# Filler matrix products on the tensor engine during the waits of layer 0's modulation rows, pool branch and layer-norm sums

A Trainium2 kernel in raw Bass, reviewed for correctness before it was run.

## The reference

~~~python
import jax, jax.numpy as jnp
from jax import lax
import numpy as np
D_MODEL = 1024
BATCH = 1
SEQ = 512
DEPTH = 2
DEC_BATCH = 1
DEC_SEQ = 32
PAST_LEN = 1024
CHUNK = 64
N_EVEN = (DEPTH + 1) // 2
N_ODD = DEPTH // 2
D_A = D_MODEL // 2
D_B = D_MODEL // 2
CONV_A_WIDTH = 31
POOL_WINDOWS = (2, 4, 8, 16)
N_POOL_GROUPS = len(POOL_WINDOWS)
D_POOL_GROUP = D_B // N_POOL_GROUPS
POOL_BUF = max(POOL_WINDOWS) - 1
D_IN_EVEN = 2 * D_A + D_B
D_C = D_MODEL
CONV_C_WIDTH = 3
PEER_HEADS = 8
PEER_NKEYS = 128
PEER_EXPERTS = PEER_NKEYS * PEER_NKEYS
PEER_TOPK = 16
PEER_DQ = 256
PEER_DHALF = PEER_DQ // 2
PEER_BLOCK = 128
N_MOD = 6
EPS = 1e-6
kernel_name = 'hybrid_conv_pool_peer_stream_step'
def rmsnorm(x, g):
    xf = x.astype(jnp.float32)
    y = xf * lax.rsqrt(jnp.mean(xf * xf, axis=-1, keepdims=True) + EPS)
    return (y * g.astype(jnp.float32)).astype(x.dtype)
def layernorm(x, g, b):
    xf = x.astype(jnp.float32)
    mu = jnp.mean(xf, axis=-1, keepdims=True)
    var = jnp.mean(jnp.square(xf - mu), axis=-1, keepdims=True)
    y = (xf - mu) * lax.rsqrt(var + EPS)
    return (y * g.astype(jnp.float32) + b.astype(jnp.float32)).astype(x.dtype)
def depthwise_causal_conv(ext, w):
    c = ext.shape[-1]
    return lax.conv_general_dilated(ext, w[:, None, :].astype(ext.dtype), window_strides=(1,),
                                    padding='VALID', dimension_numbers=('NWC', 'WIO', 'NWC'),
                                    feature_group_count=c)
def multiscale_pool(ext, pos0, t):
    p = POOL_BUF
    xf = ext.astype(jnp.float32)
    cs = jnp.concatenate([jnp.zeros_like(xf[:, :1]), jnp.cumsum(xf, axis=1)], axis=1)
    pos = pos0 + jnp.arange(t)
    outs = []
    for gi, w in enumerate(POOL_WINDOWS):
        sl = slice(gi * D_POOL_GROUP, (gi + 1) * D_POOL_GROUP)
        s = cs[:, p + 1:p + 1 + t, sl] - cs[:, p + 1 - w:p + 1 - w + t, sl]
        cnt = jnp.minimum(w, pos + 1).astype(jnp.float32)
        outs.append(s / cnt[None, :, None])
    return jnp.concatenate(outs, axis=-1).astype(ext.dtype)
def mix_even(h, prev_a, prev_b, pos0, w_in, dw_a, db_a, ln_g, ln_b, w_pool, pool_scale, w_out):
    bsz, t, _ = h.shape
    p = h @ w_in
    a_lin, a_gate, b_in = p[..., :D_A], p[..., D_A:2 * D_A], p[..., 2 * D_A:]
    a = a_lin * jax.nn.sigmoid(a_gate)
    ext_a = jnp.concatenate([prev_a, a], axis=1)
    a_conv = depthwise_causal_conv(ext_a, dw_a) + db_a
    a_out = jax.nn.silu(layernorm(a_conv, ln_g, ln_b))
    ext_b = jnp.concatenate([prev_b, b_in], axis=1)
    pooled = (multiscale_pool(ext_b, pos0, t) - b_in).reshape(bsz, t, N_POOL_GROUPS, D_POOL_GROUP)
    b_out = jnp.einsum('btgc,gcd->btgd', pooled, w_pool).reshape(bsz, t, D_B) * pool_scale
    y = jnp.concatenate([a_out, b_out], axis=-1) @ w_out
    return y, ext_a[:, -(CONV_A_WIDTH - 1):], ext_b[:, -POOL_BUF:]
def mix_odd(h, prev_c, w_in, dw_c, w_out):
    p = h @ w_in
    bg, cg, xt = p[..., :D_C], p[..., D_C:2 * D_C], p[..., 2 * D_C:]
    ext = jnp.concatenate([prev_c, cg * xt], axis=1)
    y = (bg * depthwise_causal_conv(ext, dw_c)) @ w_out
    return y, ext[:, -(CONV_C_WIDTH - 1):]
def peer(h, wq, k1, k2, u, v):
    bsz, t, d = h.shape
    m = bsz * t
    pad = (-m) % PEER_BLOCK
    blocks = jnp.pad(h.reshape(m, d), ((0, pad), (0, 0))).reshape(-1, PEER_BLOCK, d)
    def block_fn(hb):
        q = (hb @ wq).reshape(PEER_BLOCK, PEER_HEADS, PEER_DQ)
        s1 = jnp.einsum('phd,hkd->phk', q[..., :PEER_DHALF], k1)
        s2 = jnp.einsum('phd,hkd->phk', q[..., PEER_DHALF:], k2)
        v1, i1 = lax.top_k(s1, PEER_TOPK)
        v2, i2 = lax.top_k(s2, PEER_TOPK)
        cand = (v1[..., :, None] + v2[..., None, :]).reshape(PEER_BLOCK, PEER_HEADS, PEER_TOPK * PEER_TOPK)
        cidx = (i1[..., :, None] * PEER_NKEYS + i2[..., None, :]).reshape(PEER_BLOCK, PEER_HEADS, PEER_TOPK * PEER_TOPK)
        sc, sel = lax.top_k(cand, PEER_TOPK)
        eidx = jnp.take_along_axis(cidx, sel, axis=-1)
        g = jax.nn.softmax(sc.astype(jnp.float32), axis=-1).astype(hb.dtype)
        act = jax.nn.gelu(jnp.einsum('phkd,pd->phk', u[eidx], hb))
        return jnp.einsum('phk,phkd->pd', g * act, v[eidx])
    out = lax.map(block_fn, blocks).reshape(-1, d)[:m]
    return out.reshape(bsz, t, d)
def run_trunk(x, c, prev_a, prev_b, prev_c, pos0, norm_mix_g, norm_ffn_g, w_ada, b_ada,
              w_in_even, dw_a, db_a, ln_a_g, ln_a_b, w_pool, pool_scale, w_out_even,
              w_in_odd, dw_c, w_out_odd, peer_wq, peer_k1, peer_k2, peer_u, peer_v, final_g):
    new_a, new_b, new_c = [], [], []
    c_act = jax.nn.silu(c)
    for l in range(DEPTH):
        mod = c_act @ w_ada[l] + b_ada[l]
        sh1, sc1, g1, sh2, sc2, g2 = [mm[:, None, :] for mm in jnp.split(mod, N_MOD, axis=-1)]
        h = rmsnorm(x, norm_mix_g[l]) * (1 + sc1) + sh1
        i = l // 2
        if l % 2 == 0:
            y, sa, sb = mix_even(h, prev_a[i], prev_b[i], pos0, w_in_even[i], dw_a[i], db_a[i],
                                 ln_a_g[i], ln_a_b[i], w_pool[i], pool_scale[i], w_out_even[i])
            new_a.append(sa)
            new_b.append(sb)
        else:
            y, scc = mix_odd(h, prev_c[i], w_in_odd[i], dw_c[i], w_out_odd[i])
            new_c.append(scc)
        x = x + g1 * y
        h = rmsnorm(x, norm_ffn_g[l]) * (1 + sc2) + sh2
        x = x + g2 * peer(h, peer_wq[l], peer_k1[l], peer_k2[l], peer_u[l], peer_v[l])
    return rmsnorm(x, final_g), jnp.stack(new_a), jnp.stack(new_b), jnp.stack(new_c)
def setup_inputs(seed: int = 0) -> dict:
    key = jax.random.key(seed)
    ks = jax.random.split(key, 32)
    f32 = jnp.float32
    def nrm(k, shape, scale):
        return jax.random.normal(k, shape, f32) * scale
    return {
        'x_prompt': nrm(ks[0], (BATCH, SEQ, D_MODEL), 1.0),
        'x_sample': nrm(ks[1], (DEC_BATCH, DEC_SEQ, D_MODEL), 1.0),
        'state_conv_a': nrm(ks[2], (N_EVEN, DEC_BATCH, CONV_A_WIDTH - 1, D_A), 0.5),
        'state_pool_b': nrm(ks[3], (N_EVEN, DEC_BATCH, POOL_BUF, D_B), 0.5),
        'state_conv_c': nrm(ks[4], (N_ODD, DEC_BATCH, CONV_C_WIDTH - 1, D_C), 0.5),
        'c_prompt': nrm(ks[5], (BATCH, D_MODEL), 1.0),
        'c_sample': nrm(ks[6], (DEC_BATCH, D_MODEL), 1.0),
        'norm_mix_g': 1.0 + nrm(ks[7], (DEPTH, D_MODEL), 0.05),
        'norm_ffn_g': 1.0 + nrm(ks[8], (DEPTH, D_MODEL), 0.05),
        'w_ada': nrm(ks[9], (DEPTH, D_MODEL, N_MOD * D_MODEL), 0.5 * D_MODEL ** -0.5),
        'b_ada': nrm(ks[10], (DEPTH, N_MOD * D_MODEL), 0.02),
        'w_in_even': nrm(ks[11], (N_EVEN, D_MODEL, D_IN_EVEN), D_MODEL ** -0.5),
        'dw_a': nrm(ks[12], (N_EVEN, CONV_A_WIDTH, D_A), CONV_A_WIDTH ** -0.5),
        'db_a': nrm(ks[13], (N_EVEN, D_A), 0.02),
        'ln_a_g': 1.0 + nrm(ks[14], (N_EVEN, D_A), 0.05),
        'ln_a_b': nrm(ks[15], (N_EVEN, D_A), 0.02),
        'w_pool': nrm(ks[16], (N_EVEN, N_POOL_GROUPS, D_POOL_GROUP, D_POOL_GROUP), D_POOL_GROUP ** -0.5),
        'pool_scale': 1.0 + nrm(ks[17], (N_EVEN, D_B), 0.1),
        'w_out_even': nrm(ks[18], (N_EVEN, D_A + D_B, D_MODEL), (D_A + D_B) ** -0.5),
        'w_in_odd': nrm(ks[19], (N_ODD, D_MODEL, 3 * D_C), D_MODEL ** -0.5),
        'dw_c': nrm(ks[20], (N_ODD, CONV_C_WIDTH, D_C), CONV_C_WIDTH ** -0.5),
        'w_out_odd': nrm(ks[21], (N_ODD, D_C, D_MODEL), D_C ** -0.5),
        'peer_wq': nrm(ks[22], (DEPTH, D_MODEL, PEER_HEADS * PEER_DQ), D_MODEL ** -0.5),
        'peer_k1': nrm(ks[23], (DEPTH, PEER_HEADS, PEER_NKEYS, PEER_DHALF), PEER_DHALF ** -0.5),
        'peer_k2': nrm(ks[24], (DEPTH, PEER_HEADS, PEER_NKEYS, PEER_DHALF), PEER_DHALF ** -0.5),
        'peer_u': nrm(ks[25], (DEPTH, PEER_EXPERTS, D_MODEL), D_MODEL ** -0.5),
        'peer_v': nrm(ks[26], (DEPTH, PEER_EXPERTS, D_MODEL), PEER_HEADS ** -0.5),
        'final_g': 1.0 + nrm(ks[27], (D_MODEL,), 0.05),
    }
def reference(x_prompt, x_sample, state_conv_a, state_pool_b, state_conv_c, c_prompt, c_sample,
              norm_mix_g, norm_ffn_g, w_ada, b_ada, w_in_even, dw_a, db_a, ln_a_g, ln_a_b,
              w_pool, pool_scale, w_out_even, w_in_odd, dw_c, w_out_odd,
              peer_wq, peer_k1, peer_k2, peer_u, peer_v, final_g):
    bp = x_prompt.shape[0]
    dt = x_prompt.dtype
    zero_a = jnp.zeros((N_EVEN, bp, CONV_A_WIDTH - 1, D_A), dt)
    zero_b = jnp.zeros((N_EVEN, bp, POOL_BUF, D_B), dt)
    zero_c = jnp.zeros((N_ODD, bp, CONV_C_WIDTH - 1, D_C), dt)
    y_prompt, pa_a, pa_b, pa_c = run_trunk(
        x_prompt, c_prompt, zero_a, zero_b, zero_c, 0, norm_mix_g, norm_ffn_g, w_ada, b_ada,
        w_in_even, dw_a, db_a, ln_a_g, ln_a_b, w_pool, pool_scale, w_out_even,
        w_in_odd, dw_c, w_out_odd, peer_wq, peer_k1, peer_k2, peer_u, peer_v, final_g)
    y_sample, sa_a, sa_b, sa_c = run_trunk(
        x_sample, c_sample, state_conv_a, state_pool_b, state_conv_c, PAST_LEN, norm_mix_g, norm_ffn_g,
        w_ada, b_ada, w_in_even, dw_a, db_a, ln_a_g, ln_a_b, w_pool, pool_scale, w_out_even,
        w_in_odd, dw_c, w_out_odd, peer_wq, peer_k1, peer_k2, peer_u, peer_v, final_g)
    return (y_prompt, y_sample, pa_a, pa_b, pa_c, sa_a, sa_b, sa_c)
_drawn_inputs = setup_inputs
def setup_inputs(seed=0):
    import zlib
    import numpy as np
    out = dict(_drawn_inputs(seed))
    spreads = {}
    factors = {'state_pool_b': 4.306,
     'db_a': 6.307,
     'ln_a_g': 4.324,
     'ln_a_b': 7.647,
     'norm_ffn_g': 3.044}
    for name, (base, spread) in spreads.items():
        noise = np.random.default_rng([zlib.crc32(name.encode()), seed]).standard_normal(out[name].shape)
        drawn = base * np.exp(spread * noise) if base else spread * noise
        out[name] = __import__('jax').numpy.asarray(drawn.astype(out[name].dtype))
    for name, factor in factors.items():
        out[name] = (out[name] * factor).astype(out[name].dtype)
    return out
~~~

## The kernel before

This version passed the check below.

Parts that the change does not touch are left out, as marked.

~~~python
from contextlib import ExitStack, contextmanager
import numpy as np
import concourse.bass as bass
from concourse import mybir
ALU = mybir.AluOpType
ACT = mybir.ActivationFunctionType
AX = mybir.AxisListType
F32 = mybir.dt.float32
F16 = mybir.dt.float16
U32 = mybir.dt.uint32
P = 128
D = 1024
KD = D // P
LAYERS = 2
NP_, NS_ = 512, 32
T = NP_ + NS_
HALF = T // 2
DA = 512
KA = DA // P
WA, WC = 31, 3
WINDOWS = (2, 4, 8, 16)
PB = max(WINDOWS) - 1
HEADS, NKEYS, TOPK = 8, 128, 16
NQ = 2 * HEADS
EPS = 1e-6
NEG = float(np.float32(-3.0e38))
SLOT = 4096
RING = 4
PAIRS = 4
U_SCALE, W_SCALE = 32.0, 16.0
GROUPS = NKEYS // 4
BODIES = GROUPS // 2
AHEAD = GROUPS
SUB = 8
BATCH = 2 * SUB
QBUF = 4
SAMPLE = 4
ROUTE = (SAMPLE, 0, 1, 2, 3)
SPAN = {SAMPLE: 4, 0: 7, 1: 7, 2: 6, 3: 6}
TILE_BATCHES = {t: (NS_ if t == SAMPLE else P) // BATCH for t in ROUTE}
NBATCH = sum(TILE_BATCHES.values())
ADA_SLOTS, IN_SLOTS, OUT_SLOTS, Q_SLOTS = 12, (3, 6), 2, 4
BEFORE = ((5, 4), (5 + GROUPS + 6, 4 + GROUPS + 6))
EARLY = 4
FIRST_SLOTS = (0, 2, 1, 3)
TURNS = 2 * ADA_SLOTS // 4 + 1
SOLO = 7
WARM = 18
LEAD = (0, 1, 2, 4, 5)
BETWEEN = (3, 6, 7, 8, 9, 10, 11)
FREE_FROM, LAST_FREE = 9, 14
CORNER = max(WINDOWS)
ODD_ORDER = (2, 3, 4, 5, 0, 1)
EA_PAD, EB_PAD, EC_PAD = WA - 1, PB, WC - 1
EA_W, EB_W, EC_W = T + 2 * EA_PAD, T + 2 * EB_PAD, T + 2 * EC_PAD
VECTORS = [("norm_mix_g", LAYERS * KD), ("norm_ffn_g", LAYERS * KD), ("b_ada", LAYERS * 6 * KD), ("db_a", KA),
           ("ln_a_g", KA), ("ln_a_b", KA), ("pool_scale", KA), ("final_g", KD), ("dw_a", KA * WA),
           ("dw_c", KD * WC), ("c", KD * 2)]
VEC_AT = {}
VEC_N = 0
# ... lines 61 to 124 left out
BLOCK_AT, GATE_AT, TURN_AT, U_USES = _u_phase()
FIRST_BATCH = {}
for _t in ROUTE:
    FIRST_BATCH[_t] = sum(TILE_BATCHES[x] for x in ROUTE[:ROUTE.index(_t)])
TURN_NO = {_t: ROUTE.index(_t) + 1 for _t in ROUTE}
# ... lines 130 to 141 left out
QUERY_AT, SCORE_AT = _query_phase()
def place(u):
    return u % (PAIRS - 1) if u < FIRST_USES else u % PAIRS
def ada_group(s):
    return (s % 2, s // 2, 2) if s < EARLY else (s // 4 + 1, s % 4, 4)
def rows_by(turn):
    return 2 * (turn + 1) if turn < 2 else 4 * turn
def ada_buffer(s):
    if s < EARLY:
        return FIRST_SLOTS.index(s), None
    i = s - EARLY
    if i in (2, 3):
        return 2 + i, None
# ... lines 155 to 159 left out
CHUNK_AT = {c: 1 + n for n, c in enumerate(LEAD + BETWEEN)}
POOL_AT = 1 + len(CHUNK_AT)
FIRST_USES = POOL_AT + KA
# ... lines 163 to 184 left out
RESIDUAL, Q_ACT, U_USE, U_ACT = _schedule()
def build(nc, xT, vectors, state_a, state_b, state_c, w_pool, keys, whole_w, split_w, U, V,
          out_y, out_ap, out_as, out_bp, out_bs, out_cp, out_cs, gates_dram, act_dram, x_dram):
    with ExitStack() as ctx:
        def sb(name, shape, dt=F32):
            return ctx.enter_context(nc.sbuf_tensor(name, shape, dt))
        def sem(name):
            return ctx.enter_context(nc.semaphore(name))
        X = sb("X", [P, KD, T])
        H = sb("H", [P, KD, T])
        ACCF = sb("ACC", [P, KD * T])
        ACC = ACCF[:, :].rearrange("p (k t) -> p k t", k=KD)
# ... lines 197 to 200 left out
        wpool = sb("wpool", [P, KA, P])
        ones = sb("ones", [P, P])
        ident = sb("ident", [P, P])
        iota = sb("iota", [P, TOPK])
# ... lines 205 to 210 left out
        def part(at, *shape, dt=F32):
# ... lines 212 to 214 left out
            if dt is not F32:
                v = v.bitcast(dt)
            names = "abcd"[:len(shape)]
            if len(shape) > 1:
                sizes = {k: s for k, s in zip(names, shape)}
                v = v.rearrange(f"p ({' '.join(names)}) -> p {' '.join(names)}", **sizes)
# ... lines 221 to 230 left out
        EA = part(0, KA, EA_W)
        EB = part(2416, KA, EB_W)
        CONV = part(4712, KA, EB_W)
        YC = part(7008, KA, T)
        SQ = part(9184, KA, T)
        SG = part(11360, 2, T)
        PT = part(12448, 2, KA, EB_W)
        ada_at = [part(7008, SLOT), part(12448, SLOT), ring[:, 1, :], ring[:, 3, :],
                  H[:, :, :].rearrange("p k t -> p (k t)")[:, 0:SLOT], ring[:, 1, :], ring[:, 0, :]]
        BG = part(0, KD, T)
        EC = part(4352, KD, EC_W)
        YO = part(13120, KD, EC_W)
        S = part(0, 4, NQ, NKEYS)
        S5 = part(8192, 4, NKEYS)
        QT = part(8704, QBUF, T)
        ZT = part(8704 + QBUF * T, 4, NKEYS)
        QS = part(8704 + QBUF * T + 4 * NKEYS, NQ, NS_)
# ... lines 248 to 251 left out
        CAND = part(0, HEADS, TOPK * TOPK)
        ZAP = part(2048, HEADS, TOPK * TOPK)
        PICK = part(4096, P, TOPK)
        PLACE = part(6144, 2, P, dt=U32)
        PLF = part(6400, 2, P)
        HOT = arena[:, 8704:14848].bitcast(F16).rearrange("p (s a b n w) -> p s a b n w", s=2, a=3, b=SUB, n=P)
        E2, G1 = HOT[:, :, 0, :, :, :], HOT[:, :, 1:3, :, :, :]
        IT = arena[:, 17024:17152].bitcast(F16).rearrange("p (j t) -> p j t", j=2)
        GS = arena[:, 17152:17280].bitcast(F16).rearrange("p (s t) -> p s t", s=2)
        GT = part(17280, P)
        small = stat[:, :, :].rearrange("p a t -> p (a t)")
        IF = small[:, 0:256].rearrange("p (h j k) -> p h j k", h=HEADS, j=2)
        C8 = small[:, 256:384].rearrange("p (h k) -> p h k", h=HEADS)
        ZS = small[:, 384:392]
        RZ = small[:, 392:400]
        GG = small[:, 400:528].rearrange("p (h k) -> p h k", h=HEADS)
        P8 = small[:, 528:656].bitcast(U32).rearrange("p (h k) -> p h k", h=HEADS)
        KEYS = small[:, 656:912].rearrange("p (j n) -> p j n", j=2)
        stage = ACCF[:, 0:4096].rearrange("p (s g t e) -> p s g t e", s=2, g=BODIES, t=BATCH)
        HM = [a.bitcast(F16).rearrange("p (s k t) -> p s k t", s=2, k=KD) for a in (ACCF[:, :], part(8768, KD * T))]
        H16 = X[:, :, :].rearrange("p k t -> p (k t)").bitcast(F16).rearrange("p (k b s t) -> p k b s t", k=KD, b=2, s=2)
        ahead = H[:, :, :].rearrange("p (a j) t -> p a j t", a=2)
        AB = part(0, 2, 4, T)
        GB = arena[:, 4352:4352 + 2 * T * 8]
        WT = part(13056, 2 * 4 * T).bitcast(F16).rearrange("p (g s j t) -> p g s j t", g=2, s=2, j=4)
        raw = [ring[:, i, :] for i in range(2)]
        parts = [ring[:, 2 + i, :].bitcast(F16).rearrange("p (s n) -> p s n", s=2) for i in range(2)]
        PS = ctx.enter_context(nc.psum_tensor("PS", [P, PAIRS, 1024], F32))
        vec_in, x_in, state_in, pool_in, keys_in = (sem(x) for x in "vec_in x_in state_in pool_in keys_in".split())
        mm_done = sem("mm_done")
        act_read = sem("act_read")
        dve_read = sem("dve_read")
# ... lines 284 to 289 left out
        x_ready, sq_ready, std_ready, xn_ready, h_ready = (sem(x) for x in "x_ready sq_ready std_ready xn_ready h_ready".split())
        glu_ready, conv_ready, centered, ln_sig, z_ready = (
            sem(x) for x in "glu_ready conv_ready centered ln_sig z_ready".split())
        shifted, exped, gates_ready = sem("shifted"), sem("exped"), sem("gates_ready")
        hot_ready, keys_found = sem("hot_ready"), sem("keys_found")
# ... lines 295 to 307 left out
        SEG = ((0, NP_, 0), (NP_, T, 1))
        mod_at = {"sh1": 0, "sc1": 1, "g1": 2, "sh2": 3, "sc2": 4, "g2": 5}
        CONSTS = 5
        COLS = (slice(0, HALF), slice(HALF, T))
        HALF_SEG = (((0, HALF, 0),), ((HALF, NP_, 0), (NP_, T, 1)))
        PIECES = tuple((h, a, b, s) for h in range(2) for a, b, s in HALF_SEG[h])
        PASSES = ((0, 0), (0, 1), (1, 0))
        def ps(u, n=T):
            return PS[:, place(u), 0:n]
        def ps_halves(u):
            return PS[:, place(u), :].rearrange("p (b c) -> p b c", b=2)[:, :, 0:HALF]
        def ps_piece(u, h, a, b):
            return ps_halves(u)[:, h, a - h * HALF:b - h * HALF]
        block = ctx.enter_context(nc.Block())
        @block.sync
        def _(sp):
# ... lines 324 to 338 left out
            for l in range(LAYERS):
                if l == 0:
# ... lines 341 to 345 left out
                    load_raw(1, split_w[1], None)
                    load_ada(EARLY)
                    load_ada(EARLY + 1)
                    load_raw(0, split_w[2], 1)
                    sp.wait_ge(hm_split, KD)
                    load_ada(EARLY + 2)
                    sp.wait_ge(split[1], 1)
                    for s in range(EARLY + 3, EARLY + LAST_FREE):
                        if s == EARLY + FREE_FROM:
                            sp.wait_ge(split[0], 2)
                        load_ada(s)
                    sp.wait_ge(rows_done, 15 + 1)
                    load_raw(1, whole_w[2 * ADA_SLOTS + 1], None)
                    load_ada(EARLY + LAST_FREE)
                    sp.wait_ge(rows_done, 17 + 1)
                    load_raw(0, whole_w[2 * ADA_SLOTS], None)
                    for s in range(EARLY + LAST_FREE + 1, 2 * ADA_SLOTS):
                        load_ada(s)
                    for lane in range(2):
# ... lines 365 to 421 left out
                for lane in range(2):
                    sp.wait_ge(act_stored[lane], 16 * (l + 1) * BODIES)
                sp.wait_ge(mm_done, U_USE[l] + U_USES)
                sp.dma_start(X[:, :, :].rearrange("p k t -> p (k t)"), x_dram).then_inc(x_back, 16)
                def next_g(body):
# ... lines 427 to 453 left out
        def _(pe):
            w, wts, lanes = Walk(), Count(2), (Count(), Count())
            last = [None] * PAIRS
            ada_arrived = [0] * 7
            def begin(reader):
# ... lines 459 to 469 left out
            def from_turn_before(reader):
                count = w.act if reader == "act" else w.dve
                for i in range(PAIRS):
                    last[(w.use.n + i) % PAIRS] = (reader, count.at(i - PAIRS + 1))
            def project(u, i, h, ks, start, stop, ready=None):
                for k in ks:
# ... lines 476 to 493 left out
            def project_chunk(l, lane, c):
                u = begin("act" if l == 0 or KD <= c < 2 * KD else "dve")
                chunk_part(u, l, lane, c, range(KD)).then_inc(mm_done, 1)
            def split_ready(lane):
                lanes[lane].n += 1
                pe.wait_ge(split[lane], lanes[lane].at())
            def column_sums(u, src, ks, chunks, semaphore, value, gap=0):
                for k in ks:
                    pe.wait_ge(semaphore, value + k)
                    for a, b, s in SEG:
                        mm = pe.matmul(ps(u)[:, a:b], ones[:, :], src[:, k, a + s * gap:b + s * gap],
                                       start=(k == 0), stop=(k == chunks - 1))
                return mm
            def half_sums(norm, h, u):
                chunks = KD if norm % 2 else 2
                for k in range(chunks):
                    if norm % 2 == 0:
                        pe.wait_ge(squares_added, norm + h + 1)
                    elif k % 2 == 0:
                        pe.wait_ge(half_sq, 4 * (2 * norm + h) + k // 2 + 1)
                    mm = pe.matmul(ps_halves(u)[:, 0, :], ones[:, :], H[:, k, COLS[h]], start=(k == 0), stop=(k == chunks - 1))
                mm.then_inc(mm_done, 1)
            def second_half(l):
                for i in range(4):
                    project(begin("dve"), i, 1, range(KD), True, True).then_inc(mm_done, 1)
                    if i == 0:
                        half_sums(2 * l, 0, begin("dve"))
            def ada_rows(s):
                b, r, n = ada_group(s)
                i, _ = ada_buffer(s)
                ada_arrived[i] += 1
                if r == 0 and b:
                    pe.wait_ge(rows_read, b)
                pe.wait_ge(ada_in[i], 16 * ada_arrived[i])
                for k in range(KD):
                    at = k % 4 * 32
                    mm = pe.matmul(PS[at:at + 32, PAIRS - 1, 0:512], cact[:, k, 6 - 2 * r:38 - 2 * r],
                                   ada_at[i][:, k * 512:(k + 1) * 512], start=(r == 0 and k < 4), stop=(r == n - 1 and k >= 4))
                mm.then_inc(rows_done, 1)
            def ada_turn(b):
                if b:
                    pe.wait_ge(turn_read, b)
                pe.wait_ge(rows_read, b + 1)
                for m in range(4):
                    mm = pe.matmul(PS[:, PAIRS - 1, 512 + 8 * m:520 + 8 * m], mod_rows[:, b % 2, m * P:(m + 1) * P], pick_row,
                                   start=True, stop=True)
                mm.then_inc(turn_done, 1)
            def pool_branch(g):
                u = begin("dve")
                for a, b, s in SEG:
                    o = EB_PAD * (1 + s)
                    mm = pe.matmul(ps(u)[:, a:b], wpool[:, g, :], PT[:, g % 2, g, a + o:b + o], start=True, stop=True)
                mm.then_inc(mm_done, 1)
            def first_pair(norm, i, h, of):
                u = begin("act")
                for k in range(KD):
                    if i == 0:
                        pe.wait_ge(h_split, (2 * norm + h) * KD + k + 1)
                    for c in range(2):
                        at = k * 512 + (2 * i + c) * P
                        for n, (pw, ph) in enumerate(PASSES):
                            mm = pe.matmul(ps_halves(u)[:, c, :], parts[0][:, pw, at:at + P], of(ph, k),
                                           start=(k == n == 0), stop=(k == KD - 1 and n == 2))
                mm.then_inc(mm_done, 1)
            def first_slot(norm, of):
                split_ready(0)
                for i, h in ((0, 0), (1, 0), (0, 1), (1, 1)):
                    first_pair(norm, i, h, lambda ph, k: of(h, ph, k))
                    if (i, h) == (0, 0):
                        half_sums(norm, 1, begin("dve"))
            def queries(l):
                first_slot(2 * l, lambda h, ph, k: H16[:, k, h, ph, :])
                pe.wait_ge(keys_in, 16 * (l + 1))
                for c in range(2):
                    scores(l, c)
                for c in range(4, NQ):
                    lane = c // 4 % 2
                    if c % 4 == 0:
                        split_ready(lane)
                    u = begin("act")
                    for k in range(KD):
                        for n, (pw, ph) in enumerate(PASSES):
                            for half in range(2):
                                mm = pe.matmul(ps_halves(u)[:, half, :], parts[lane][:, pw, k * 512 + c % 4 * P:k * 512 + (c % 4 + 1) * P],
                                               H16[:, k, half, ph, :], start=(k == n == 0), stop=(k == KD - 1 and n == 2))
                    mm.then_inc(mm_done, 1)
                    scores(l, c - 2)
                for c in range(NQ - 2, NQ):
                    scores(l, c)
                sample_scores(l)
            def scores(l, c):
                u = begin("act")
                pe.wait_ge(act_read, Q_ACT[l] + QUERY_AT[c] + 1)
                for t in range(4):
                    mm = pe.matmul(PS[:, place(u), t * P:(t + 1) * P], QT[:, c % QBUF, t * P:(t + 1) * P], keyT[:, c, :],
                                   start=True, stop=True)
                mm.then_inc(mm_done, 1)
            def sample_scores(l):
                u = begin("act")
                pe.wait_ge(act_read, Q_ACT[l] + QUERY_AT[NQ - 1] + 1)
                for x in range(4):
                    for g in range(4):
                        c, at = 4 * g + x, g * NS_
                        mm = pe.matmul(PS[at:at + NS_, place(u), x * NKEYS:(x + 1) * NKEYS], QS[:, c, :], keyT[:, c, :],
                                       start=True, stop=True)
                mm.then_inc(mm_done, 1)
            def u_block(lane, j):
                u = begin("act")
                for k in range(KD):
                    for n, (pu, ph) in enumerate(PASSES):
                        for half in range(2):
                            mm = pe.matmul(ps_halves(u)[:, half, :], parts[lane][:, pu, k * 512 + j * P:k * 512 + (j + 1) * P],
                                           H16[:, k, half, ph, :],
                                           start=(k == n == 0), stop=(k == KD - 1 and n == 2))
                mm.then_inc(mm_done, 1)
            def turn_picks(n, sample):
                u = begin("act")
                pe.wait_ge(keys_found, n)
                pe.wait_ge(gates_ready, n)
                if sample:
                    for g in range(4):
                        at = g * NS_
                        for j in range(2):
                            pe.matmul(PS[at:at + NS_, place(u), j * P:j * P + NS_], KEYS[:, j, 0:NS_], ident[:, at:at + NS_],
                                      start=True, stop=True)
                        mm = pe.matmul(PS[at:at + NS_, place(u), 2 * P:2 * P + NS_], GG[:, 0:2, :].rearrange("p h k -> p (h k)"),
                                       ident[:, at:at + NS_], start=True, stop=True)
                else:
                    for j in range(2):
                        pe.transpose(ps(u)[:, j * P:(j + 1) * P], KEYS[:, j, :], ident[:, :])
                    mm = pe.transpose(ps(u)[:, 2 * P:3 * P], GG.rearrange("p h k -> p (h k)"), ident[:, :])
                mm.then_inc(mm_done, 1)
            def gate_step(buf, half):
                u = begin("act")
                for i in range(SUB):
                    b, e = 4 * half + i // 2, i % 2
                    for n in range(2):
                        mm = pe.matmul(ps(u, 1024)[:, i * P:(i + 1) * P], E2[:, buf, b, :, e], G1[:, buf, n, b, :, e],
                                       start=(n == 0), stop=(n == 1))
                mm.then_inc(mm_done, 1)
            def v_group(lane, grp):
                pe.wait_ge(split[lane], lanes[lane].at(1))
                for c in range(KD):
                    u = begin("dve")
                    for j in range(4):
                        if c == 0:
                            pe.wait_ge(w_ready, wts.at(j + 1))
                        for n, (pv, pw) in enumerate(PASSES):
                            for half in range(2):
                                mm = pe.matmul(ps_halves(u)[:, half, :], parts[lane][:, pv, j * D + c * P:j * D + (c + 1) * P],
                                               WT[:, grp, pw, j, half * HALF:(half + 1) * HALF],
                                               start=(j == n == 0), stop=(j == 3 and n == 2))
                    mm.then_inc(mm_done, 1)
                wts.n += 4
                lanes[lane].n += 1
            def last_v_group(l):
                split_ready(1)
                def pair(u, i, h):
                    for j in range(4):
                        if i == h == 0:
                            pe.wait_ge(w_ready, wts.at(j + 1))
                        for c in range(2):
                            at = j * D + (2 * i + c) * P
                            for n, (pv, pw) in enumerate(PASSES):
                                mm = pe.matmul(ps_halves(u)[:, c, :], parts[1][:, pv, at:at + P], WT[:, 1, pw, j, COLS[h]],
                                               start=(j == n == 0), stop=(j == 3 and n == 2))
                    mm.then_inc(mm_done, 1)
                for i in range(4):
                    pair(begin("dve"), i, 0)
                pair(begin("dve"), 0, 1)
                half_sums(2 * l + 1, 0, begin("dve"))
                for i in range(1, 3):
                    pair(begin("dve"), i, 1)
                pair(begin("dve"), 3, 1)
                if l + 1 == LAYERS:
                    half_sums(2 * l + 1, 1, begin("dve"))
                wts.n += 4
            for l in range(LAYERS):
                if l == 0:
                    pe.wait_ge(consts_made, 1)
                    for _ in range(WARM):
                        pe.matmul(PS[:, PAIRS - 1, 0:P], ones[:, :], ones[:, :], start=True, stop=True)
                    pe.wait_ge(consts_made, CONSTS)
                    pe.wait_ge(cact_ready, 3)
                    column_sums(begin("dve"), H, range(KD), KD, sq_ready, 1).then_inc(mm_done, 1)
                    for s in FIRST_SLOTS[0:2]:
                        ada_rows(s)
                    ada_turn(0)
                    ada_rows(FIRST_SLOTS[2])
                    lead = [begin("act") for _ in LEAD[0:3]]
                    pe.wait_ge(early_split, 1)
                    chunk_part(lead[0], 0, 0, LEAD[0], range(KD // 2), lambda k: pe.wait_ge(hm_split, k + 1))
                    ada_rows(FIRST_SLOTS[3])
                    chunk_part(lead[1], 0, 0, LEAD[1], range(KD // 2))
                    ada_turn(1)
                    chunk_part(lead[2], 0, 0, LEAD[2], range(KD // 2))
                    split_ready(0)
                    for u, c in zip(lead, LEAD):
                        chunk_part(u, 0, 0, c, range(KD // 2, KD), lambda k: pe.wait_ge(hm_split, k + 1)).then_inc(mm_done, 1)
                    split_ready(1)
                    for c in LEAD[3:]:
                        project_chunk(0, 1, c)
                    for n, c in enumerate(BETWEEN):
                        ada_rows(EARLY + 2 * n)
                        ada_rows(EARLY + 2 * n + 1)
                        if c == 8:
                            split_ready(0)
                        project_chunk(0, c // 4 % 2, c)
                        if n % 2:
                            ada_turn(n // 2 + 2)
                    for s in range(EARLY + 2 * len(BETWEEN), 20):
                        ada_rows(s)
                    ada_rows(20)
                    ada_turn(5)
                    pe.wait_ge(pool_in, 16)
                    pe.wait_ge(pooled, 1)
                    for g in range(KA - 1):
                        pool_branch(g)
                    ada_rows(21)
                    pool_branch(KA - 1)
                    ada_rows(22)
                    ada_rows(23)
                    ada_turn(6)
                    u_sum, u_sq, u0, u1 = (begin("dve") for _ in range(4))
                    column_sums(u_sum, CONV, range(KA), KA, conv_ready, 1, EA_PAD).then_inc(mm_done, 1)
                    column_sums(u_sq, SQ, range(KA), KA, sq_ready, KD + 1).then_inc(mm_done, 1)
                    pe.wait_ge(turn_read, TURNS)
                    split_ready(0)
                    pe.wait_ge(dve_read, 1 + KA)
                    project(u0, 0, 0, range(KA, KD), True, False)
                    project(u1, 1, 0, range(KA, KD), True, False)
                    split_ready(1)
                    u2 = begin("dve")
                    project(u2, 2, 0, range(KA, KD), True, False)
                    u3 = begin("dve")
                    project(u3, 3, 0, range(KA, KD), True, False)
                    for i, u in enumerate((u0, u1, u2, u3)):
                        project(u, i, 0, range(KA), False, True, lambda k: pe.wait_ge(z_ready, k + 1)).then_inc(mm_done, 1)
                else:
                    first_slot(1, lambda h, ph, k: HM[1][:, ph, k, COLS[h]])
                    for i, slot in enumerate(ODD_ORDER):
                        if i:
                            split_ready(i % 2)
                            for c in range(4 * slot, 4 * slot + 4):
                                project_chunk(1, i % 2, c)
                    for i in range(4):
                        if i % 2 == 0:
                            split_ready(i // 2)
                        project(begin("dve"), i, 0, range(KD), True, True,
                                lambda k: pe.wait_ge(z_ready, KA + k + 1)).then_inc(mm_done, 1)
                second_half(l)
                queries(l)
                m = 0
                for tile in ROUTE:
                    for i in range(SPAN[tile]):
                        lane = m % 2
                        pe.wait_ge(split[lane], lanes[lane].at(1))
                        for j in range(4):
                            u_block(lane, j)
                            if j == 0 and i == turn_group(tile):
                                turn_picks(l * len(ROUTE) + TURN_NO[tile], tile == SAMPLE)
                            for s in gate_steps(tile, i, j):
                                if s % 2 == 0:
                                    pe.wait_ge(hot_ready, l * NBATCH + FIRST_BATCH[tile] + s // 2 + 1)
                                gate_step((FIRST_BATCH[tile] + s // 2) % 2, s % 2)
                        lanes[lane].n += 1
                        m += 1
                for m in range(GROUPS - 2, GROUPS):
                    lane = m % 2
                    pe.wait_ge(split[lane], lanes[lane].at(1))
# ... lines 764 to 775 left out
        def _(act):
            w, lanes = Walk(), (Count(), Count())
            def next_use():
                act.wait_ge(mm_done, w.use.at(1))
                return w.take("act")
            def squares(src, dst, chunks, semaphore, value):
# ... lines 782 to 804 left out
            def high(lane, scale):
                lanes[lane].n += 1
                act.wait_ge(raw_in[lane], lanes[lane].at() * 16)
                act.wait_ge(mm_done, w.use.at())
                act.activation(parts[lane][:, 0, :], raw[lane], ACT.Copy, scale=scale).then_inc(high_made[lane], 1)
            def store_state(dst, src):
                act.dma_start(dst, src).then_inc(state_out, 16)
            act.dma_start(EA[:, :, EA_PAD + NP_:2 * EA_PAD + NP_], state_a).then_inc(state_in, 16)
            act.dma_start(EB[:, :, EB_PAD + NP_:2 * EB_PAD + NP_], state_b).then_inc(state_in, 16)
            act.dma_start(wpool[:, :, :], w_pool).then_inc(pool_in, 16)
# ... lines 815 to 817 left out
            def take_rows(b):
                act.wait_ge(rows_done, rows_by(b))
                act.copy(mod_rows[:, b % 2, :], PS[:, PAIRS - 1, 0:512]).then_inc(rows_read, 1)
            def take_turn(b):
                act.wait_ge(turn_done, b + 1)
                if b < 2:
                    act.copy(mod[:, 0, 0:16, :].rearrange("p (r h m) s -> p m r h s", r=2, h=2)[:, :, :, b, :],
                             PS[:, PAIRS - 1, 512:544].rearrange("p (m r s) -> p m r s", m=4, r=4)[:, :, 0:2, :]).then_inc(turn_read, 1)
                    return
                l, at = (b - 1) // 3, (b - 1) % 3 * 16
                act.copy(mod[:, l, at:at + 16, :].rearrange("p (r m) s -> p m r s", r=4),
                         PS[:, PAIRS - 1, 512:544].rearrange("p (m r s) -> p m r s", m=4, r=4)).then_inc(turn_read, 1)
            def take_chunk(c):
                u = next_use()
                g = c % 4
                if 4 <= c < 8:
# ... lines 834 to 837 left out
                    return
                dst, pad = (EA, EA_PAD) if c < 4 else (EB, EB_PAD)
                for h, a, b, s in PIECES:
                    ins = act.activation(dst[:, g, a + pad * (1 + s):b + pad * (1 + s)], ps_piece(u, h, a, b), ACT.Copy,
                                         scale=1.0 / U_SCALE)
                ins.then_inc(act_read, 1)
            def take_pool(g):
                act.wait_ge(mm_done, w.use.at(1))
                u = w.take("dve")
                act.activation(Z16[:, 0, KA + g, :], ps(u), ACT.Identity, scale=vecs("pool_scale")[:, g:g + 1]).then_inc(z_high, 1)
# ... lines 848 to 850 left out
            for l in range(LAYERS):
# ... lines 852 to 878 left out
                if l == 0:
                    act.wait_ge(consts_made, CONSTS)
                    act.wait_ge(state_in, 32)
                    for c in LEAD:
                        take_chunk(c)
                    for n, c in enumerate(BETWEEN):
                        if n % 2:
                            take_rows(n // 2 + 2)
# ... lines 887 to 899 left out
                    act.wait_ge(glu_ready, KA)
                    store_state(out_ap, EA[:, :, NP_:NP_ + EA_PAD])
                    store_state(out_as, EA[:, :, EA_W - EA_PAD:EA_W])
                    act.wait_ge(act_read, w.act.at())
                    store_state(out_bp, EB[:, :, NP_:NP_ + EB_PAD])
# ... lines 905 to 968 left out
                def take_scores(c):
                    u = next_use()
                    act.copy(S[:, :, c, :], PS[:, place(u), 0:512].rearrange("p (t n) -> p t n", t=4)).then_inc(act_read, 1)
                take_pair(0, 0)
                modulate_half(2 * l, 1)
# ... lines 974 to 989 left out
                u = next_use()
                act.copy(S5, PS[:, place(u), 0:512].rearrange("p (x n) -> p x n", x=4)).then_inc(act_read, 1)
                def gelu(dst):
                    u = next_use()
# ... lines 994 to 1012 left out
                for tile in ROUTE:
                    for i in range(SPAN[tile]):
                        room(m)
                        for j in range(4):
# ... lines 1017 to 1019 left out
                            if (i, j) == ((1, 0) if tile == SAMPLE else (2, 1)):
                                act.wait_ge(shifted, l * len(ROUTE) + TURN_NO[tile])
                                act.activation(GG, GG, ACT.Exp).then_inc(exped, 1)
                            for s in gate_steps(tile, i, j):
# ... lines 1024 to 1053 left out
        def _(pool):
            steps = 0
            def link(ins):
# ... lines 1057 to 1059 left out
                pool.wait_ge(pool_step, steps)
            pool.memset(ones[:, :], 1.0).then_inc(consts_made, 1)
            link(pool.memset(ident[:, :], 0.0))
            pool.affine_select(out=ident[:, :], in_=ident[:, :], compare_op=ALU.not_equal, fill=1.0, base=0,
                               pattern=[[-1, P]], channel_multiplier=1).then_inc(consts_made, 1)
            pool.iota(iota[:, :], [[1, TOPK]], base=0, channel_multiplier=0,
                      allow_small_or_imprecise_dtypes=True)
            pool.iota(pairs[:, :, :], [[1, P], [0, 2]], base=0, channel_multiplier=0,
                      allow_small_or_imprecise_dtypes=True).then_inc(consts_made, 1)
            for g, wnd in enumerate(WINDOWS):
                pool.memset(inv_count[:, g, wnd - 1:CORNER], 1.0 / wnd)
                for i in range(WINDOWS[g - 1] - 1 if g else 0, wnd - 1):
                    ins = pool.memset(inv_count[:, g:KA, i:i + 1], 1.0 / (i + 1))
            link(ins)
            pool.memset(EA[:, :, 0:EA_PAD], 0.0).then_inc(consts_made, 1)
            pool.memset(EB[:, :, 0:EB_PAD], 0.0).then_inc(consts_made, 1)
            for l in range(LAYERS):
# ... lines 1077 to 1084 left out
        def _(dve):
            w, step, lanes, wf = Walk(), Count(), (Count(), Count()), Count()
            carried = [0]
            def next_use():
                dve.wait_ge(mm_done, w.use.at(1))
                return w.take("dve")
            def link(ins):
# ... lines 1092 to 1171 left out
            for l in range(LAYERS):
# ... lines 1173 to 1216 left out
                if l == 0:
                    w.take("act", POOL_AT - 1)
                    def glu(c):
                        dve.wait_ge(act_read, max(CHUNK_AT[c], CHUNK_AT[4 + c]))
                        for a, b, s in SEG:
                            o = EA_PAD * (1 + s)
                            ins = dve.tensor_tensor(EA[:, c, a + o:b + o], EA[:, c, a + o:b + o], SG[:, c % 2, a:b], ALU.mult)
                        ins.then_inc(glu_ready, 1)
                    def pool_windows():
# ... lines 1226 to 1243 left out
                        ins.then_inc(pooled, 1)
                    wide = T + EA_PAD
                    done = [0] * KA
                    def conv_tap(c, i):
# ... lines 1248 to 1251 left out
                        if i == 0:
                            ins = dve.tensor_scalar(CONV[:, c, :], EA[:, c, 0:wide], tap, vecs("db_a")[:, c:c + 1],
                                                    ALU.mult, ALU.add)
                        else:
                            dve.wait_ge(dve_step, done[c])
                            ins = dve.scalar_tensor_tensor(out=CONV[:, c, :], in0=EA[:, c, i:i + wide], scalar=tap,
                                                           in1=CONV[:, c, :], op0=ALU.mult, op1=ALU.add)
                        if i < WA - 1:
# ... lines 1260 to 1262 left out
                        else:
                            ins.then_inc(conv_ready, 1)
                    for n in range(2 * WA + SOLO):
                        if n < 2 * WA:
# ... lines 1267 to 1280 left out
                        if n == 56:
                            low(0, 1.0)
                    dve.wait_ge(conv_ready, KA)
                    u = next_use()
                    for k in range(KA):
# ... lines 1286 to 1430 left out
                def normalize(tile, n):
                    dve.wait_ge(exped, l * len(ROUTE) + TURN_NO[tile])
                    link(dve.tensor_reduce(ZS[:, 0:n], GG[:, 0:n, :], AX.X, ALU.add))
                    link(dve.reciprocal(RZ[:, 0:n], ZS[:, 0:n]))
                    dve.tensor_tensor(GG[:, 0:n, :], GG[:, 0:n, :], RZ[:, 0:n].unsqueeze(2).to_broadcast([P, n, TOPK]),
                                      ALU.mult).then_inc(gates_ready, 1)
                def hot(tile, b):
                    n = FIRST_BATCH[tile] + b
                    if n >= 2:
                        before = [(t, n - 2 - FIRST_BATCH[t]) for t in ROUTE if 0 <= n - 2 - FIRST_BATCH[t] < TILE_BATCHES[t]][0]
                        dve.wait_ge(mm_done, u_base + GATE_AT[before[0], 2 * before[1] + 1] + 1)
                    buf = n % 2
                    def of(values):
# ... lines 1444 to 1498 left out
                def add_and_prepare(body, lane):
                    done = w.use.at()
                    for c in range(KD):
# ... lines 1502 to 1504 left out
                        if c in (1, 3, 5, 6):
                            j = (1, 3, 5, 6).index(c)
                            if j == 0:
                                dve.wait_ge(act_in[lane], act_turn(body, lane))
                                dve.wait_ge(g_in, (body + (1 - lane)) * 16 + 16 * (l * BODIES + 1))
                                dve.wait_ge(mm_done, done)
                            weigh(AB[:, lane, j, :], gates_of(body + (1 - lane))[:, :, 4 * lane + j], lane, j)
                def add_pair(i, h):
# ... lines 1513 to 1568 left out
def kernel(**inputs):
# ... lines 1570 to 1615 left out
    args = [nc.dram_tensor(k, v.shape, F32, kind="ExternalInput").ap() for k, v in arrays.items()]
    args += [nc.dram_tensor(k, shape, F32, kind="ExternalOutput").ap() for k, shape in outs.items()]
    scratch = {"gates_dram": (P, BODIES, T, 8), "act_dram": (P, AHEAD, 4 * T), "x_dram": (P, KD * T)}
    args += [nc.dram_tensor(k, shape, F32, kind="Internal").ap() for k, shape in scratch.items()]
# ... lines 1620 to 1628 left out
~~~

## The change

The tensor engine has gaps in layer 0: it waits for the last modulation weight slots to arrive and for the depthwise convolution to finish. The change fills those gaps with counted 128x128 products of `ones`, so that the array's clock does not fall back before the projections that follow. The products go to columns 640:768 of the last PSUM pair, which nothing reads. The layer-norm column sum is split before its last chunk so that filler can run during that wait too.

~~~diff
--- before.py
+++ after.py
@@ -537,8 +537,11 @@
                 for m in range(4):
                     mm = pe.matmul(PS[:, PAIRS - 1, 512 + 8 * m:520 + 8 * m], mod_rows[:, b % 2, m * P:(m + 1) * P], pick_row,
                                    start=True, stop=True)
                 mm.then_inc(turn_done, 1)
+            def idle_products(n):
+                for _ in range(n):
+                    pe.matmul(PS[:, PAIRS - 1, 640:640 + P], ones[:, :], ones[:, :], start=True, stop=True)
             def pool_branch(g):
                 u = begin("dve")
                 for a, b, s in SEG:
                     o = EB_PAD * (1 + s)
@@ -700,10 +703,12 @@
                             split_ready(0)
                         project_chunk(0, c // 4 % 2, c)
                         if n % 2:
                             ada_turn(n // 2 + 2)
-                    for s in range(EARLY + 2 * len(BETWEEN), 20):
-                        ada_rows(s)
+                    ada_rows(18)
+                    idle_products(30)
+                    ada_rows(19)
+                    idle_products(8)
                     ada_rows(20)
                     ada_turn(5)
                     pe.wait_ge(pool_in, 16)
                     pe.wait_ge(pooled, 1)
@@ -711,12 +716,16 @@
                         pool_branch(g)
                     ada_rows(21)
                     pool_branch(KA - 1)
                     ada_rows(22)
+                    idle_products(13)
                     ada_rows(23)
                     ada_turn(6)
                     u_sum, u_sq, u0, u1 = (begin("dve") for _ in range(4))
-                    column_sums(u_sum, CONV, range(KA), KA, conv_ready, 1, EA_PAD).then_inc(mm_done, 1)
+                    column_sums(u_sum, CONV, range(KA - 1), KA, conv_ready, 1, EA_PAD)
+                    idle_products(8)
+                    column_sums(u_sum, CONV, range(KA - 1, KA), KA, conv_ready, 1, EA_PAD).then_inc(mm_done, 1)
+                    idle_products(10)
                     column_sums(u_sq, SQ, range(KA), KA, sq_ready, KD + 1).then_inc(mm_done, 1)
                     pe.wait_ge(turn_read, TURNS)
                     split_ready(0)
                     pe.wait_ge(dve_read, 1 + KA)
~~~

## The check

The check is the build for the chip, then a run in the instruction-level simulator with its race detector on. The run must end, and the outputs must be finite and agree with the reference within bounds. The ways it can end:

A. it passes
B. a data race: two accesses to the same memory (SBUF, PSUM or DRAM) that nothing orders, a PSUM bank conflict among them
C. a semaphore race: a wait that different increments can meet, or an increment or clear that is not ordered with a wait and can change what the wait sees
D. deadlock or hang: instructions wait on each other for ever, whether the build finds the cycle, the simulator stops, or the run times out
E. NaN or inf turns up in an output or on the way
F. wrong values: finite, but they differ from the reference by more than the check allows
G. a read of memory that was never written or still holds another tile's data, or an access out of bounds
H. the build refuses the kernel: no space, an operand or instruction that the hardware rules do not allow, or a check of the builder such as low-precision accumulation
I. the chip stops the program with an error

## The review, before the run

**Where the filler lands.** `PS` is [128, 4, 1024] fp32, so each pair is two 2 KiB banks. `PS[:, PAIRS - 1, 640:640 + P]` is columns 128:256 of bank 7. The modulation rows accumulate in `PS[at:at + 32, PAIRS - 1, 0:512]`, which is bank 6. The turned rows are at `512 + 8 * m`, columns 0:32 of bank 7. The filler therefore shares bank 7, on all four quadrants, with the data that ACT reads in `take_turn`.

**Accumulation bits, safe.** `start=True` clears bits in bank 7 only. The open row group (`start=(r == 0 and k < 4)`) is in bank 6. The products in `ada_turn` are single-matmul groups, so clearing their bits loses no data. `u_sum` is use 17, in pair 1, so filler between its third and fourth chunk does not disturb its sum.

**Pair reuse, safe by bytes.** `POOL_AT` is 13 and `FIRST_USES` is 17. Uses 0 to 16 go to pairs 0 to 2. Uses 17 to 20 (`u_sum`, `u_sq`, `u0`, `u1`) go to pairs 1, 2, 3 and 0. `u0` takes pair 3, but its first product follows all the filler in PE order and starts a fresh group.

**Split column sum, safe.** `range(KA - 1)` and then `range(KA - 1, KA)` keep `start` at k=0 and `stop` at k=3. The waits are still `conv_ready` 1 to 4. There is still one `mm_done` increment, on the last product. The new `ada_rows(18)`, `(19)`, `(20)` sequence makes the same calls as the old loop plus the old line.

**Operands, deadlock, numerics, safe.** `ones` is covered by the wait for `CONSTS`. Filler neither waits nor increments, so no count moves and no wait cycle appears. Its result is finite and is never read.

**Filler against ACT's read of bank 7, doubtful.** `take_turn(b)` copies `PS[:, PAIRS - 1, 512:544]` and increments `turn_read`. After `ada_turn(0)`, each PE write to bank 7 used to follow `pe.wait_ge(turn_read, b)` or `pe.wait_ge(turn_read, TURNS)`. `idle_products` has no such wait.

- `idle_products(30)` follows `ada_rows(18)`. The last turn issued is `ada_turn(4)`, so safety needs `turn_read >= 5`. PE has waited only for 4.
- `ada_rows(16)` waits `rows_read >= 5`, which comes from `take_rows(4)`. `ada_turn(4)` itself needs that count, so it precedes `take_turn(4)`.
- The chunk with n=6 is use 12 in pair 0, and the pair's previous occupant is use 9, the n=3 chunk. Its release comes before `take_turn(4)` in ACT's order.
- `ada_rows(18)` waits only for a load; the visible wait before that load is on `rows_done`, a PE count. No visible line closes this edge. The 8 products after `ada_rows(19)` are in the same position.
- `idle_products(13)` after `ada_rows(22)` may be covered: `pool_branch(3)` reuses the pair of `pool_branch(0)`, whose release may imply that `take_turn(5)` is done. The ACT order is hidden.
- The groups of 8 and 10 follow `ada_turn(6)`. They need `turn_read >= 7`, but `pe.wait_ge(turn_read, TURNS)` comes after them.

The columns are disjoint. The Trainium skill's page "PSUM — Partial Sum Buffer" says that two engines on one bank and quadrant collide even at different columns, and that the guard must be by bank. A detector that orders PSUM accesses by bank reports the matmul against ACT's copy, however far apart they run. A detector that compares bytes, or only real overlap in time, would probably stay silent: ACT's copy of 32 columns is short, and about two row slots and a chunk separate `ada_turn(4)` from the first filler.

**Least trust:** the first `idle_products(30)`, against `take_turn(4)` on bank 7. The same fault recurs ahead of the `TURNS` wait.

Chances: A 42%, B 51%, C 1%, D 1%, E 0.5%, F 1.5%, G 1%, H 1.5%, I 0.5%.

Forecast: B

## The result

The version failed with a data race.

~~~text
PsumBankConflict: PSUM bank conflict (core 0): PE WRITE(PS) and the earlier Activation READ(PS) both use PSUM bank 7, partitions 0-31, and nothing orders them: the earlier instruction is Activation instruction #68 and engine PE is only synchronized with Activation instructions through #64. Two engines may not access one 2048-byte PSUM bank within the same 32-partition quadrant at the same time, reads included and whether or not their bytes overlap (here partitions 0-127 on Activation and 0-127 on PE): the bank is one single-ported RAM per partition and the hardware does not arbitrate. On trn2 the NEFF runs to completion and NRT reports TRAINIUM_NC_ERROR_TYPE_PSUM_COLLISION (NRT_EXEC_COMPLETED_WITH_ERR, code 1004), a colliding read can return corrupted data and a colliding Activation or DVE write is mostly dropped; measured for every pairing of a PE write, an Activation read or write and a DVE read or write in one block, clean across quadrants and across banks. Order the two with a semaphore wait, or put them on different banks. (neuron-cc's scheduler fences such pairs, in a pass concourse does not run; Tile serializes the accesses to each PSUM bank.)
Prior Instruction I-22674 : ACT TensorCopy wait:S[turn_done]>=5 out=[dt.float32@mod_set+96:[[192, 128], [2, 4], [8, 4], [1, 2]]] in=[dt.float32@PS_set+3584:[[4096, 128], [1, 32]]]  update:S[turn_read]++1
Current Instruction I-1612 :  PE Matmult out=[dt.float32@PS_set+3712:[[4096, 128], [1, 128]]] in=[dt.float32@ones_set:[[128, 128], [1, 128]], dt.float32@ones_set:[[128, 128], [1, 128]]] start_tensor_calc=True stop_tensor_calc=True tile_size=(128, 128) tile_position=(0, 0) 
~~~

## The repair

A later version passed the same check. Against the failing version:

~~~diff
--- before.py
+++ after.py
@@ -532,19 +532,20 @@
                 mm.then_inc(rows_done, 1)
             def ada_turn(b):
                 if b:
                     pe.wait_ge(turn_read, b)
                 pe.wait_ge(rows_read, b + 1)
                 for m in range(4):
                     mm = pe.matmul(PS[:, PAIRS - 1, 512 + 8 * m:520 + 8 * m], mod_rows[:, b % 2, m * P:(m + 1) * P], pick_row,
                                    start=True, stop=True)
                 mm.then_inc(turn_done, 1)
-            def idle_products(n):
+            def idle_products(n, turns):
+                pe.wait_ge(turn_read, turns)
                 for _ in range(n):
                     pe.matmul(PS[:, PAIRS - 1, 640:640 + P], ones[:, :], ones[:, :], start=True, stop=True)
             def pool_branch(g):
                 u = begin("dve")
                 for a, b, s in SEG:
                     o = EB_PAD * (1 + s)
                     mm = pe.matmul(ps(u)[:, a:b], wpool[:, g, :], PT[:, g % 2, g, a + o:b + o], start=True, stop=True)
                 mm.then_inc(mm_done, 1)
             def first_pair(norm, i, h, of):
@@ -699,38 +700,38 @@
                     for n, c in enumerate(BETWEEN):
                         ada_rows(EARLY + 2 * n)
                         ada_rows(EARLY + 2 * n + 1)
                         if c == 8:
                             split_ready(0)
                         project_chunk(0, c // 4 % 2, c)
                         if n % 2:
                             ada_turn(n // 2 + 2)
                     ada_rows(18)
-                    idle_products(30)
+                    idle_products(30, 5)
                     ada_rows(19)
-                    idle_products(8)
+                    idle_products(8, 5)
                     ada_rows(20)
                     ada_turn(5)
                     pe.wait_ge(pool_in, 16)
                     pe.wait_ge(pooled, 1)
                     for g in range(KA - 1):
                         pool_branch(g)
                     ada_rows(21)
                     pool_branch(KA - 1)
                     ada_rows(22)
-                    idle_products(13)
+                    idle_products(13, 6)
                     ada_rows(23)
                     ada_turn(6)
                     u_sum, u_sq, u0, u1 = (begin("dve") for _ in range(4))
                     column_sums(u_sum, CONV, range(KA - 1), KA, conv_ready, 1, EA_PAD)
-                    idle_products(8)
+                    idle_products(8, 7)
                     column_sums(u_sum, CONV, range(KA - 1, KA), KA, conv_ready, 1, EA_PAD).then_inc(mm_done, 1)
-                    idle_products(10)
+                    idle_products(10, 7)
                     column_sums(u_sq, SQ, range(KA), KA, sq_ready, KD + 1).then_inc(mm_done, 1)
                     pe.wait_ge(turn_read, TURNS)
                     split_ready(0)
                     pe.wait_ge(dve_read, 1 + KA)
                     project(u0, 0, 0, range(KA, KD), True, False)
                     project(u1, 1, 0, range(KA, KD), True, False)
                     split_ready(1)
                     u2 = begin("dve")
                     project(u2, 2, 0, range(KA, KD), True, False)
~~~

## Why

**The two accesses.** The tool names an Activation copy that waits on `turn_done` 5 and reads `PS_set+3584`. `take_turn(b)` waits with `act.wait_ge(turn_done, b + 1)`, so b is 4. The output agrees: `mod_set+96` is the start of layer 1, and b=4 gives l=1, at=0. The address 3584 is 3*1024+512, so the copy reads `PS[:, PAIRS - 1, 512:544]`. The matmul writes at 3712 = 3*1024+640, with `ones` as both operands. That is `pe.matmul(PS[:, PAIRS - 1, 640:640 + P], ones[:, :], ones[:, :], start=True, stop=True)`. Both lie in the second half of pair 3, which is bank 7.

**Why nothing orders them.** `take_turn(4)` raises `turn_read` to 5 when its copy completes. In code order on PE:

- `ada_turn(4)` follows the n=5 chunk. It waits for `turn_read` 4 and `rows_read` 5, writes the turned rows and raises `turn_done` to 5, which releases the copy.
- `ada_rows(16)` waits for `rows_read` 5, which `ada_turn(4)` already required. `take_rows(4)` supplies it and cannot vouch for the later copy.
- `ada_rows(17)`, the n=6 chunk and `ada_rows(18)` follow. Slots 17 and 18 have r of 1 and 2, so they wait only for their loads. Whatever the n=6 chunk waits for on Activation, the tool's count puts it no later than #64.
- `idle_products(30)` then writes bank 7 with no wait of its own.

The first `wait_ge` of PE on `turn_read` 5 is in `ada_turn(5)`, later in the code. The tool says the same in numbers: the copy is Activation instruction #68 and PE is synchronized only through #64. The columns are disjoint, but the check counts the whole bank.

The reported matmul must come before `ada_turn(5)`, so it belongs to the group of 30 or to the first group of 8. The message does not say which. The group of 30 comes first, and between the two groups PE waits only for the load in `ada_rows(19)`.

**The repair.** `pe.wait_ge(turn_read, turns)` at the head of `idle_products` is the cure. The semaphore is raised by the copy itself, so each filler starts only after the last issued turn has been read. The counts match the turns issued so far:

- Before the groups of 30 and 8, turns 0 to 4 have been issued, so 5.
- Before the group of 13, `ada_turn(5)` has been added, so 6.
- After `ada_turn(6)`, 7, which equals `TURNS` = 2*12//4+1.

The next copy in the other direction was already safe. It waits for `turn_done`, which PE raises after the filler in program order. This is real ordering on the shared bank and not a way round the detector. The later version passed with it.

The repeated counts on the second call with 5 and the second call with 7 add no ordering beyond the call before them. The split column sum and the unrolled `ada_rows` calls were kept unchanged in the passing version, so they are not the fault.

**Not settled.** The run stopped at the first conflict, so it does not show whether the later groups were also unordered. The groups of 8 and 10 precede `pe.wait_ge(turn_read, TURNS)`, and no line shown before that wait orders them after the copy in `take_turn(6)`. The group of 13 may have been covered by the pair reuse in `pool_branch`. What Activation instruction #64 is, and whether the two accesses would overlap in time, is not shown.

## On a chip

Yes, whenever the filler actually meets the copy: the page "PSUM — Partial Sum Buffer" and the tool message both say that the run then completes with status 1004, and that a colliding read can return wrong data, here the modulation values for layer 1. Whether they meet is a matter of timing that no run shown settles. The code has no wait that would keep them apart.

## The review in hindsight

The forecast and the place were right. The deciding step was "safety needs `turn_read >= 5`. PE has waited only for 4", after bank 7 had been placed by address, together with trying the waits of `ada_rows(16)`, the n=6 chunk and `ada_rows(18)`. The tool named exactly that copy.

One count is wrong. The review says "about two row slots and a chunk separate `ada_turn(4)` from the first filler"; the code has three row slots, 16, 17 and 18, and one chunk. That distance was used only to argue that a detector looking for overlap in time might stay silent, so the forecast did not turn on it.

The 42% for a pass rested on not knowing how the detector compares accesses. The message settles that: it goes by bank and by synchronization, "whether or not their bytes overlap".

## What to carry to other kernels

When filler work or a new write goes to spare PSUM columns, look up its 2 KiB bank and list every other engine that reads or writes that bank in the same quadrants, disjoint columns included. For each, find the wait that the writer has already passed and compare its count with the number of accesses issued so far. A wait for the previous round, or one that stands later in the code, does not order the current access.
